# A change to a kernel

A Trainium2 kernel in raw Bass. Each change is traced through the code before it is run; then its result is given, and at the end why.

## The inputs

From the reference program:

~~~python
D_MODEL = 1024
BATCH = 1
SEQ = 1024
DEPTH = 1
MIX_WIDTH = D_MODEL
SB_HEADS = 8
SB_HEAD_DIM = 64
SB_WIDTH = SB_HEADS * SB_HEAD_DIM
SB_SCALE = SB_HEAD_DIM ** -0.5
MLA_HEADS = 4
QK_NOPE = 128
QK_ROPE = 64
V_DIM = 128
Q_LORA = 256
KV_LORA = 128
MLA_WIDTH = MLA_HEADS * V_DIM
MLA_SCALE = (QK_NOPE + QK_ROPE) ** -0.5
ROPE_BASE = 10000.0
IN_COLS = 3 * SB_WIDTH + Q_LORA + KV_LORA + QK_ROPE
D_FF = 4 * D_MODEL
BLOCK_Q = 128
NORM_EPS = 1e-6
_first_inputs = first_inputs
_narrow_inputs = first_inputs
DEPTH_2 = 2
BLOCK = 128
HEAD_DIM = 64
N_HEADS_FOX = 16
N_HEADS_DIL = 16
WIDTH_FOX = N_HEADS_FOX * HEAD_DIM
WIDTH_DIL = N_HEADS_DIL * HEAD_DIM
DIL_PATTERNS = ((128, 1), (512, 4), (2048, 16))
N_HEADS_RET = 4
RET_QK_DIM = 256
RET_V_DIM = 512
RET_CHUNK = 128
ROT_BASE = 10000.0
EPS = 1e-6
NEG = -1e30
N_EVEN = (DEPTH_2 + 1) // 2
N_ODD = DEPTH_2 // 2
EVEN_IN = 4 * WIDTH_FOX + N_HEADS_FOX + 4 * WIDTH_DIL
EVEN_MIX = WIDTH_FOX + WIDTH_DIL
f32 = jnp.float32
def setup_inputs(seed=0):
    out = dict(first_inputs(seed))
    for name, value in second_inputs(seed + 1).items():
        if name != "x":
            out[name + "_2"] = value
    return out
def setup_inputs(seed=0):
    import zlib
    import numpy as np
    out = dict(_drawn_inputs(seed))
    spreads = {}
    factors = {'even_norm_2': 8.0, 'even_b_f_2': 3.947, 'odd_norm_2': 64.0, 'final_norm_2': 7.38}
    for name, (base, spread) in spreads.items():
        noise = np.random.default_rng([zlib.crc32(name.encode()), seed]).standard_normal(out[name].shape)
        drawn = base * np.exp(spread * noise) if base else spread * noise
        out[name] = __import__('jax').numpy.asarray(drawn.astype(out[name].dtype))
    for name, factor in factors.items():
        out[name] = (out[name] * factor).astype(out[name].dtype)
    return out
~~~

## The kernel

This version passes the check below. Parts that the changes do not touch are left out, as marked.

~~~python
from contextlib import ExitStack
import numpy as np
import concourse.bass as bass
from concourse import mybir
ALU = mybir.AluOpType
ACT = mybir.ActivationFunctionType
F32 = mybir.dt.float32
FR = mybir.dt.float32r
BF16 = mybir.dt.bfloat16
I32 = mybir.dt.int32
P = 128
SEQ = 1024
D = 1024
KT = D // P
TT = SEQ // P
HALF = 512
EPS = 1e-6
NEG = -1e30
SB_HEADS, SB_DIM = 8, 64
SB_WIDTH = SB_HEADS * SB_DIM
MLA_HEADS, NOPE, ROPE, V_DIM = 4, 128, 64, 128
Q_LORA, KV_LORA = 256, 128
# ... lines 23 to 29 left out
RET_HEADS, RET_QK, RET_V = 4, 256, 512
# ... lines 31 to 37 left out
    def __init__(self, sem):
        self.sem = sem
        self.base = 0
    def at(self, v):
        return v + self.base
    def close(self, counts):
        self.base += counts
# ... lines 45 to 52 left out
    half = RET_QK // 2
# ... lines 54 to 64 left out
def program(nc, x, positions, attn_norm_g, w_in, q_a_norm_g, w_q_b, kv_a_norm_g, w_kv_b, sb_out_norm_g,
# ... lines 66 to 70 left out
    def allocator(ctx, stage):
        def sb(name, shape, dt=F32):
            return ctx.enter_context(nc.sbuf_tensor(f"{stage}_{name}", shape, dt))
        return sb
    sb0 = allocator(top, "all")
    ps = top.enter_context(nc.psum_tensor("ps", [P, 8, HALF], F32))
# ... lines 77 to 82 left out
    stored = sem("stored")
    squares = sem("squares")
    squares_dve = sem("squares_dve")
    mean_sq = sem("mean_sq")
    ln_done = sem("ln_done")
    root = sem("root")
# ... lines 89 to 91 left out
    hi_done = sem("hi_done")
    lo_done = sem("lo_done")
    w_raw = [sem(f"w_raw{i}") for i in range(5)]
    w_go = sem("w_go")
    w_hi = sem("w_hi")
    w_lo = sem("w_lo")
    w_used = sem("w_used")
    dense_done = sem("dense_done")
    dense_out = sem("dense_out")
# ... lines 101 to 117 left out
    av_done = sem("av_done")
# ... lines 119 to 124 left out
    rot_step = sem("rot_step")
    decayed = sem("decayed")
    pv_done = sem("pv_done")
    stats_done = sem("stats_done")
# ... lines 129 to 132 left out
    step_dve = sem("step_dve")
# ... lines 134 to 162 left out
    UH = sb0("u_hi", [P, KT, SEQ], FR)
    UL = sb0("u_lo", [P, KT, SEQ], FR)
# ... lines 165 to 168 left out
    ones = sb0("ones", [P, P])
    R = sb0("roots_spread", [P, SEQ])
    small = sb0("small", [P, P])
    LATENTS = (Q_LORA + KV_LORA) // P
    NGAIN = 5 * KT + LATENTS
    gain_cols = small[:, 0:NGAIN]
    sums = small[:, NGAIN:NGAIN + 4 * KT].rearrange("p (a t) -> p a t", t=TT)
# ... lines 176 to 182 left out
    flat = lambda g: g.rearrange("a n -> (a n)")
    one = lambda g: g.rearrange("a k n -> (a k) n")
# ... lines 185 to 189 left out
        def _(act):
            load_exp_and_ln()
        @block.sync
        def _(sp):
            sp.sem_inc(stored.sem, 16)
        @block.vector
        def _(dve):
            for m in h_out:
                dve.sem_inc(m.sem, 16)
            dve.sem_inc(head_out.sem, 1)
            dve.sem_inc(y_out.sem, 1)
        @block.gpsimd
        def _(pool):
            nc.gpsimd.memset(ident[:], 0.0).then_inc(step_pool.sem, 1)
            nc.gpsimd.memset(mask_causal[:], 0.0).then_inc(step_pool.sem, 1)
            nc.gpsimd.memset(mask_strict[:], 0.0).then_inc(step_pool.sem, 1)
            nc.gpsimd.memset(ones[:], 1.0)
            pool.wait_ge(step_pool.sem, step_pool.at(3))
            nc.gpsimd.affine_select(out=ident[:], in_=ident[:], compare_op=ALU.not_equal, fill=1.0, base=0,
                                    pattern=[[-1, P]], channel_multiplier=1).then_inc(step_pool.sem, 1)
            nc.gpsimd.affine_select(out=mask_causal[:], in_=mask_causal[:], compare_op=ALU.is_ge, fill=NEG,
                                    base=0, pattern=[[-1, P]], channel_multiplier=1)
            nc.gpsimd.affine_select(out=mask_strict[:], in_=mask_strict[:], compare_op=ALU.is_gt, fill=NEG,
                                    base=0, pattern=[[-1, P]], channel_multiplier=1)
            pool.wait_ge(step_pool.sem, step_pool.at(4))
            nc.gpsimd.tensor_copy(ident16[:], ident[:]).then_inc(step_pool.sem, 1)
# ... lines 216 to 219 left out
    def rstd_chain_act(act, v, ln, r):
        act.wait_ge(mean_sq.sem, mean_sq.at(1))
        nc.scalar.activation(ln, v, ACT.Ln).then_inc(ln_done.sem, 1)
        act.wait_ge(ln_done.sem, ln_done.at(1))
        nc.scalar.activation(r, ln, ACT.Exp, scale=-0.5).then_inc(root.sem, 1)
# ... lines 225 to 240 left out
    def norm_stage(stage, segments, src=None, resident=None, dest=None, in_place=False, hi=None, lo=None, save=None,
                   ahead=None, opening=True, beside=None):
        ctx = ExitStack()
        sb = allocator(ctx, stage)
# ... lines 245 to 254 left out
        ss, v, ln, r, q = (stat[:, i] for i in range(5))
# ... lines 256 to 260 left out
        block = nc.Block()
# ... lines 262 to 286 left out
            def _(pool):
                if ahead is not None:
                    w, per, unit = ahead
                    w_open_pool(pool, w)
                    for u in range(w.slots):
                        w_split(pool, w, 0, per, u, fresh=True)
                if beside is not None:
                    beside(pool)
            @block.scalar
            def _(act):
                for t in range(0, TT, 2):
                    if src is not None:
                        act.wait_ge(tile_in[t // 2].sem, tile_in[t // 2].at(16))
                    if t:
                        act.wait_ge(squares.sem, squares.at(t // 2 * ns))
                    for s, (c0, w, g) in enumerate(segments):
                        nc.scalar.activation(junk[:, c0:c0 + w], xt[:, t, c0:c0 + w], ACT.Square,
                                             accum_out=ss[:, s, t:t + 1]).then_inc(squares.sem, 1)
                rstd_chain_act(act, v, ln, r)
                if turning:
                    for t in range(TT):
                        for g in range(ng):
                            n = ng * t + g
                            act.wait_ge(turned.sem, turned.at(n + 1))
                            nc.scalar.activation(hi[place(t, g)], banks(n), ACT.Copy).then_inc(hi_done.sem, 1)
# ... lines 312 to 354 left out
            def _(pe):
                if ahead is not None:
                    w_open_pe(pe, ahead[0], opening)
                if turning:
                    for t in range(TT):
                        pe.wait_ge(normed.sem, normed.at(t + 1))
                        for g in range(ng):
                            n = ng * t + g
                            if n >= 4:
                                pe.wait_ge(lo_done.sem, lo_done.at(n - 3))
                            for c, k in enumerate(groups[g]):
                                last = nc.tensor.transpose(ps[:, n % 4, c * P:c * P + P],
                                                           xn[:, t % 2, k * P:k * P + P], ident[:])
                            last.then_inc(turned.sem, 1)
# ... lines 369 to 386 left out
    def turn_norm_stage(stage, segments, hi, lo, src=None, resident=None, save=None, ahead=None, opening=True,
                        beside=None, diagonal=None, more=(), idle=(0, 0)):
        ctx = ExitStack()
        sb = allocator(ctx, stage)
# ... lines 391 to 394 left out
        GT_ = TT // 2
# ... lines 396 to 414 left out
        block = nc.Block()
        with block:
# ... lines 417 to 438 left out
            def _(pool):
                if ahead is not None:
                    w, per, unit = ahead
                    w_open_pool(pool, w)
                    pool.wait_ge(normed.sem, normed.at(TT))
                    for u in range(w.slots):
                        w_split(pool, w, 0, per, u, fresh=True)
                if beside is not None:
                    beside(pool)
# ... lines 448 to 478 left out
            def _(dve):
# ... lines 480 to 512 left out
                def diagonals(g):
                    ss, v, ln, r, q = group_stat(g)
# ... lines 515 to 596 left out
    def turn_act(act, gain, twice=False):
        v, ln = roots[:, 2, :], roots[:, 3, :]
# ... lines 599 to 613 left out
        for half in range(2):
            last = nc.scalar.activation(R[:, half * HALF:(half + 1) * HALF], ps[:, ROOT_BANK + half, :], ACT.Copy)
        last.then_inc(spread_out.sem, 1)
    def turn_dve(dve, gain, twice=False):
# ... lines 618 to 641 left out
        if twice:
# ... lines 643 to 647 left out
            nc.vector.tensor_scalar(v, v, 1.0 / D, EPS, ALU.mult, ALU.add).then_inc(turn_mean.sem, 1)
# ... lines 649 to 667 left out
    class Slots:
        def __init__(self, parts):
            self.parts = parts
        def __getitem__(self, at):
# ... lines 672 to 681 stand in the diff
                                          for parts, t in zip((base.raw, base.hi, base.lo) if base else (0, 0, 0),
                                                              (raw, hi, lo)))
    def w_load(sp, w, it, per, u, parts):
        sp.wait_ge(w_lo.sem, w_lo.at(it * per + u + 1))
        for dst, src in parts(w.raw[:, u % w.slots, :]):
            sp.dma_start(dst, src).then_inc(w_raw[u % w.slots].sem, 16)
    def w_open_pool(pool, w):
        pool.sem_inc(w_lo.sem, w.slots)
    def w_open_low(pool):
        pool.sem_inc(w_lo.sem, LOW_UNITS)
    def w_open_pe(pe, w, opening=True):
        pe.sem_inc(w_used.sem, w.slots - (1 if opening else 0))
# ... lines 694 to 697 left out
    def w_split(pool, w, it, per, u, loads=1, fresh=False, narrow=0):
        s = u % w.slots
        uses = per // w.slots
        pool.wait_ge(w_raw[s].sem, w_raw[s].at((it * uses + u // w.slots + 1) * 16 * loads))
        if not fresh:
            pool.wait_ge(w_used.sem, w_used.at(it * per + u + 1))
        pool.sem_inc(w_go.sem, 1)
        raw, hi, lo = w.raw[:, s, :], w.hi[:, s, :], w.lo[:, s, :]
        if u < narrow:
            raw, hi, lo = apart(raw, RET_QK), together(hi, RET_QK), together(lo, RET_QK)
        nc.gpsimd.tensor_copy(hi, raw).then_inc(w_hi.sem, 1)
# ... lines 709 to 712 left out
    def w_close(w, rounds, per, opening=True):
# ... lines 714 to 730 left out
    def w_split_all(pool, w, rounds, per, ahead, narrow=0):
# ... lines 732 to 742 left out
    def turn_ident(dst, times):
        for _ in range(times):
            nc.tensor.transpose(dst, ident[:], ident[:])
    def product(dst, lhs, rhs, first, last, opens=False):
# ... lines 747 to 755 left out
    def dense_unit(w, u, dst, half, opens=False):
        tiles = w_tiles(w, u)
# ... lines 758 to 767 left out
    def out_unit(weight):
        rows = weight.rearrange("(k p) n -> p k n", p=P)
# ... lines 770 to 781 left out
    def ret_unit(weight):
        rows = weight.rearrange("(k p) n -> p k n", p=P)
        qk_w, v_w = RET_HEADS * RET_QK, RET_HEADS * RET_V
        def unit(it, u):
            if u < 4:
                a, base = u % 2, qk_w * (u // 2)
                return lambda raw: [(raw.rearrange("p (k c) -> p k c", c=RET_QK),
                                     rows[:, 4 * a:4 * a + 4, bass.ds(it * RET_QK + base, RET_QK)])]
            if u < 8:
                a = u - 4
                return lambda raw: [(raw.rearrange("p (k c) -> p k c", c=RET_V),
                                     rows[:, 2 * a:2 * a + 2, bass.ds(it * RET_V + 2 * qk_w, RET_V)])]
            return cols(weight, it * RET_V + 2 * qk_w + v_w + (u - 8) * P)
# ... lines 795 to 801 stand in the diff
        ND = 2 * per
        KN, QN, VN, RC, RS = (X[:, i, :] for i in range(5))
        NEXT = (KN, QN, VN)
        QHL, KHH, KLO = (sb(name, [P, 2, SEQ], FR) for name in ("q_hi_lo", "k_hi_hi", "k_lo"))
        V = sb("v", [P, 2, TT, P])
# ... lines 807 to 810 left out
        PT = sb("probsT", [P, RING, HALF])
# ... lines 812 to 822 stand in the diff
        O = ps[:, 6, :]
        DENSE = ps[:, 7, :]
        CYCLES = 8
        NCY = CYCLES * rounds
        STEPS = 3 * CYCLES
# ... lines 828 to 855 left out
        PIECES = [1] * STEPS
        PIECES[2] = PIECES[5] = PIECES[8] = PIECES[20] = 2
        PIECES[9] = PIECES[21] = PIECES[22] = PIECES[23] = 0
# ... lines 859 to 873 left out
        def main(hh):
# ... lines 875 to 880 stand in the diff
            def _(sp):
                sp.dma_start(pos, positions.rearrange("b s -> (b s)").partition_broadcast(P))\
                    .then_inc(step_pos.sem, 16)
                sp.dma_start(rf[:], tables["rope"]).then_inc(step_pos.sem, 16)
                for p in range(1, rounds):
                    for u in range(per):
                        w_load(sp, w, p, per, u, cols(weight, p * P + bases[u]))
                for v, unit in enumerate(low_units + latent_units):
                    w_load(sp, w, rounds + v // per, per, v % per, unit)
            @block.gpsimd
            def _(pool):
                nc.gpsimd.memset(KLO[SB_DIM:P, 0, :].bitcast(F32), 0.0).then_inc(step_pool.sem, 1)
                pool.wait_ge(step_pool.sem, step_pool.at(1))
# ... lines 894 to 911 stand in the diff
                    m = main(hh)
                    n = 2 * (2 * p + hh)
                    pool.wait_ge(dense_out.sem, dense_out.at(ND * p + 2))
# ... lines 915 to 917 left out
                    pool.sem_inc(w_go.sem, 1)
                    nc.gpsimd.tensor_copy(KHH[m, hh, :], KN[m, :]).then_inc(doubled.sem, 1)
# ... lines 920 to 928 left out
                for p in range(1, rounds):
                    split_unit(per * (p + 1))
                    split_keys(p, 0)
                    split_unit(per * (p + 1) + 1)
# ... lines 933 to 941 stand in the diff
                    n, piece = e // 4, e % 4
# ... lines 943 to 945 left out
                    tiles = w_tiles(w, u)
# ... lines 947 to 949 left out
                    if piece == 3:
                        last.then_inc(dense_done.sem, 1)
                def turn_v(p, g):
                    pe.wait_ge(dense_out.sem, dense_out.at(ND * p + ND))
# ... lines 954 to 959 left out
                def scores(long, c):
# ... lines 961 to 965 left out
                        pe.wait_ge(doubled.sem, doubled.at(2 * g + 2))
# ... lines 967 to 972 stand in the diff
                        c1 = max(min(c0 + HALF, n), c0 + 2 * P)
# ... lines 974 to 986 left out
                def weigh(h):
# ... lines 988 to 995 left out
                    for i, j in enumerate(js):
# ... lines 997 to 1002 stand in the diff
# ... lines 1003 to 1008 left out
                for h in range(3 * NCY):
# ... lines 1010 to 1018 left out
                    for e in eighths_at(h):
                        if e % 4 == 0:
                            pe.wait_ge(dense_out.sem, dense_out.at(ND * nxt + e // 4))
                            if e == 0:
                                pe.wait_ge(v_out_dve.sem, v_out_dve.at(2 * nxt))
                        eighth(nxt, e, DENSE)
                    if k == 1:
                        weigh(h - 1)
# ... lines 1027 to 1032 stand in the diff
                    u, half = n // 2, n % 2
# ... lines 1034 to 1040 left out
                    act.wait_ge(dense_done.sem, dense_done.at(ND * p + n + 1))
                    nc.scalar.activation(NEXT[u][:, half * HALF:(half + 1) * HALF], src, ACT.Copy,
                                         scale=SB_DIM ** -0.5 if u == 1 and p < rounds else 1.0)\
                        .then_inc(dense_out.sem, 1)
                def split_of(p, hh, i):
# ... lines 1046 to 1049 left out
                    act.wait_ge(dense_out.sem, dense_out.at(ND * p + 2 + 2 * i))
# ... lines 1051 to 1105 left out
                for h in range(3 * NCY):
# ... lines 1107 to 1125 left out
                    if nxt < rounds:
                        for hh, i in SPLITS.get(s, ()):
# ... lines 1128 to 1136 stand in the diff
                    g = 2 * p + hh
# ... lines 1138 to 1141 left out
                def v_rows(p, g):
                    dve.wait_ge(v_turned.sem, v_turned.at(2 * p + g + 1))
                    nc.vector.tensor_copy(V[:, p % 2, 4 * g:4 * g + 4, :],
                                          DENSE.rearrange("p (t c) -> p t c", c=P)).then_inc(v_out_dve.sem, 1)
                def later(long, c):
# ... lines 1147 to 1158 left out
                    nc.vector.tensor_tensor(r, S, r, ALU.subtract).then_inc(scores_taken.sem, 1)
                def rope_half(n):
                    i, half = divmod(n - 2 * per, 2)
                    at = slice(half * HALF, (half + 1) * HALF)
                    dve.wait_ge(dense_done.sem, dense_done.at(ND * rounds + n + 1))
# ... lines 1164 to 1211 left out
                for h in range(3 * NCY):
# ... lines 1213 to 1224 left out
                    if nxt < rounds:
                        if s == 15:
                            split_lo_of(nxt, 0)
                        if s >= STEPS - 2:
# ... lines 1229 to 1234 stand in the diff
        for n in range(UNITS - per, UNITS):
            w_raw[n % per].close(raw_ready(n))
# ... lines 1237 to 1257 left out
    def even_stage(stage, kinds, rounds, weight, bases, b_f, w, after, X):
        ctx = ExitStack()
        sb = allocator(ctx, stage)
        per = 4
        total = rounds * len(kinds)
        starts = [i * rounds for i in range(len(kinds))]
        QN, KN, VN, GN = (X[:, i, :] for i in range(4))
        NEXT = (QN, KN, VN, GN)
# ... lines 1266 to 1282 left out
        bias = X[:, 6:8, :]
# ... lines 1284 to 1291 left out
        S = [ps[:, 0:2, :].rearrange("p b c -> p (b c)"), ps[:, 2:4, :].rearrange("p b c -> p (b c)")]
        T = [ps[:, 4, :], ps[:, 5, :]]
        O = ps[:, 6, :]
        HALF_BANK = (7, 1, 3, 7, 7, 1, 3, 7)
        ND = 8
# ... lines 1297 to 1299 left out
        first = [0] + ends[:-1]
# ... lines 1301 to 1332 left out
        block = nc.Block()
        with block:
# ... lines 1335 to 1370 left out
            def _(pool):
# ... lines 1372 to 1375 left out
                def split(pair, u):
                    s = u % w.slots
                    pool.wait_ge(w_raw[s].sem, w_raw[s].at((pair * 2 + u // 2 + 1) * 16))
                    pool.wait_ge(dense_done.sem, dense_done.at(ND * pair + 2 * u - 2))
                    pool.sem_inc(w_go.sem, 1)
                    nc.gpsimd.tensor_copy(w.hi[:, s, :], w.raw[:, s, :]).then_inc(w_hi.sem, 1)
                    pool.wait_ge(w_hi.sem, w_hi.at(pair * per + u + 1))
                    nc.gpsimd.tensor_tensor(w.lo[:, s, :], w.raw[:, s, :], w.hi[:, s, :].bitcast(F32),
                                            ALU.subtract).then_inc(w_lo.sem, 1)
# ... lines 1385 to 1918 left out
    def latent_units(q_b, kv_b):
# ... lines 1920 to 1931 left out
        def nope(raw):
# ... lines 1933 to 1942 stand in the diff
        KV_ROOT = r[:, TT:2 * TT]
        QT = Q_LORA // P
# ... lines 1945 to 1950 left out
        def k_cols(h):
            at = slice(h * (NOPE + V_DIM), h * (NOPE + V_DIM) + NOPE)
# ... lines 1953 to 1959 stand in the diff
                JOBS += [("rp", it, half), ("rs", it, half)]
# ... lines 1961 to 1963 left out
        ROPES = [n for n, job in enumerate(JOBS) if job[0] in ("rp", "rs")]
# ... lines 1965 to 1971 stand in the diff
                engine.wait_ge(rot_step.sem, rot_step.at(3 * (i // 2) + i % 2 + 1))
            elif n in ON_ACT:
                engine.wait_ge(dense_out.sem, dense_out.at(ON_ACT.index(n) + 1))
            else:
                engine.wait_ge(part_done.sem, part_done.at(ON_DVE.index(n) + 1))
        def main(hh):
# ... lines 1978 to 1994 stand in the diff
                        last = nc.tensor.matmul(ps[:, SPREAD + t // 4, t % 4 * P:t % 4 * P + P], ones[:],
# ... lines 1996 to 2010 stand in the diff
                    if job == "v":
# ... lines 2012 to 2016 left out
                    else:
                        for k in range(QT):
                            lhs = q_cols(k, j) if job == "qn" else rope_cols(0 if job == "rp" else 1, j, k)
                            last = product(dst, lhs, (CH[:, k, at], CL[:, k, at]), k == 0, k == QT - 1)
# ... lines 2021 to 2032 stand in the diff
                    at = slice(half * HALF, half * HALF + HALF)
                    act.wait_ge(dense_done.sem, dense_done.at(n + 1))
                    if job == "qn":
                        ins = nc.scalar.activation(QN[:, j, at], ps[:, n % BANKS, :], ACT.Copy)
                    else:
                        ins = nc.scalar.activation(V[:, j, :], ps[:, n % BANKS, :], ACT.Copy,
                                                   scale=KV_ROOT[:, j:j + 1])
                    ins.then_inc(dense_out.sem, 1)
                def rope_hi(it):
                    act.wait_ge(rot_step.sem, rot_step.at(6 * it + 6))
                    for hh in range(2):
# ... lines 2044 to 2053 stand in the diff
                        rope_hi(1)
                act.wait_ge(spread_done.sem, spread_done.at(1))
                for half in range(2):
                    nc.scalar.activation(R[:, half * HALF:(half + 1) * HALF], ps[:, SPREAD + half, :], ACT.Copy)\
                        .then_inc(spread_out.sem, 1)
# ... lines 2059 to 2071 stand in the diff
                    at = slice(half * HALF, half * HALF + HALF)
                    n = ROPES[4 * it + 2 * half]
                    b = 6 * it + 3 * half
                    dve.wait_ge(dense_done.sem, dense_done.at(n + 1))
                    nc.vector.tensor_tensor(QR[:, at], ps[:, n % BANKS, :], RC[:, at], ALU.mult)\
                        .then_inc(rot_step.sem, 1)
                    dve.wait_ge(dense_done.sem, dense_done.at(n + 2))
# ... lines 2079 to 2083 left out
                    nc.vector.tensor_tensor(QR[:, at], QR[:, at], TR, ALU.add).then_inc(rot_step.sem, 1)
                def rope_lo(it):
                    for hh in range(2):
                        dve.wait_ge(split_hi.sem, split_hi.at(1 + 2 * it + hh + 1))
                        nc.vector.tensor_tensor(QRP[main(1 - hh), 2 * it + hh, :], QR[main(hh), :],
                                                QRP[main(hh), 2 * it + hh, :].bitcast(F32), ALU.subtract)\
                            .then_inc(split_lo.sem, 1)
# ... lines 2091 to 2100 stand in the diff
                dve.wait_ge(split_hi.sem, split_hi.at(3))
# ... lines 2102 to 2108 left out
                nc.vector.tensor_tensor(KRL, KR[:], KRH.bitcast(F32), ALU.subtract).then_inc(split_lo.sem, 1)
                for n in ON_DVE:
# ... lines 2111 to 2113 left out
                    dve.wait_ge(dense_done.sem, dense_done.at(n + 1))
                    nc.vector.tensor_tensor(KN[:, j, at], ps[:, n % BANKS, :], R[:, at], ALU.mult)\
# ... lines 2116 to 2123 stand in the diff
        spread_out.close(2)
        dense_done.close(len(JOBS))
        dense_out.close(len(ON_ACT))
        part_done.close(len(ON_DVE))
        rot_step.close(12)
# ... lines 2129 to 2141 stand in the diff
        junk, gains = R[:, 0:W], R[:, W:2 * W]
        xn = sb("xn", [P, 2, W])
        sums = sb("sums", [P, 5, TT])
        ss, v, ln, r, q = (sums[:, i, :] for i in range(5))
        SL = ps[:, 0:2, :].rearrange("p b c -> p (b c)")
        SS = ps[:, 2, :]
        T = [ps[:, 3, :], ps[:, 4, :]]
        O = [ps[:, 5, :], ps[:, 6, :]]
        TURN = ps[:, 7, :]
        CYCLES = 4
        NCY = CYCLES * MLA_HEADS
# ... lines 2153 to 2184 left out
        block = nc.Block()
        with block:
            @block.sync
            def _(sp):
                sp.dma_start(bias[:], tables["causal"]).then_inc(table_in.sem, 16)
                sp.dma_start(gains, g_sb.partition_broadcast(P)).then_inc(gain_in.sem, 16)
                of = OM.rearrange("(t p) d -> p t d", p=P)
                for i in range(4):
                    sp.dma_start(x[:, 2 * i:2 * i + 2, :], of[:, 2 * i:2 * i + 2, 0:W]).then_inc(tile_in[i].sem, 16)
# ... lines 2194 to 2417 left out
        raw, hi, lo = w.raw[:, u, :], w.hi[:, u, :], w.lo[:, u, :]
# ... lines 2419 to 2423 left out
    def out_stage(stage, ktiles, weight, residual, X, from_dram, w, ahead, before_loads=None, squared=False, save=None,
                  first_gain=None, following=None, narrow=False):
        ctx = ExitStack()
        sb = allocator(ctx, stage)
        per = ktiles // 2
# ... lines 2429 to 2437 left out
        block = nc.Block()
        with block:
            @block.sync
            def _(sp):
                if first_gain is not None:
                    sp.dma_start(first_gains[:], first_gain.partition_broadcast(P)).then_inc(gain_in.sem, 16)
                w_load_all(sp, w, 2, per, out_unit(weight), ahead)
                if following is not None:
                    sp.wait_ge(w_lo.sem, w_lo.at(2 * per + w.slots))
                    for u in range(w.slots):
                        for dst, src in following(0, u)(w.raw[:, u, :]):
                            sp.dma_start(dst, src).then_inc(w_raw[u].sem, 16)
                if save is not None:
                    rows = save.rearrange("(t p) d -> p t d", p=P)
                    for i in range(4):
                        sp.wait_ge(added.sem, added.at(2 * TT + 2 * i + 2))
                        sp.dma_start(rows[:, 2 * i:2 * i + 2, :], X[:, 2 * i:2 * i + 2, :]).then_inc(saved.sem, 16)
            @block.gpsimd
            def _(pool):
                w_split_all(pool, w, 2, per, ahead)
                if following is not None:
                    pool.wait_ge(w_lo.sem, w_lo.at(2 * per + w.slots))
                    split_following(pool, w, 0, 2 * per, 2 * per + 1, narrow)
# ... lines 2461 to 2545 left out
    def mlp_stage(stage, up, down, h, w, few, save, first_gain, following):
        ctx = ExitStack()
        sb = allocator(ctx, stage)
        GT_ = 4
        rounds = D_FF // (GT_ * P)
        per = 2 * GT_
# ... lines 2552 to 2560 left out
        block = nc.Block()
        with block:
            @block.sync
            def _(sp):
                for u in range(few.slots, w.slots):
                    for dst, src in unit(0, u)(w.raw[:, u, :]):
                        sp.dma_start(dst, src).then_inc(w_raw[u].sem, 16)
                sp.dma_start(first_gains[:], first_gain.partition_broadcast(P)).then_inc(gain_in.sem, 16)
                w_load_all(sp, w, rounds, per, unit, True)
                sp.wait_ge(w_lo.sem, w_lo.at(total + w.slots))
                for u in range(few.slots):
                    for dst, src in following(0, u)(w.raw[:, u, :]):
                        sp.dma_start(dst, src).then_inc(w_raw[u].sem, 16)
                rows = save.rearrange("(t p) d -> p t d", p=P)
                for i in range(4):
                    sp.wait_ge(added.sem, added.at(4 + 16 * (rounds - 1) + TT + 2 * i + 2))
                    sp.dma_start(rows[:, 2 * i:2 * i + 2, :], h[:, 2 * i:2 * i + 2, :]).then_inc(saved.sem, 16)
# ... lines 2578 to 2717 left out
    def retention_stage(stage, weight, w, after, X):
        ctx = ExitStack()
        sb = allocator(ctx, stage)
        per = 12
# ... lines 2722 to 2725 left out
        rows = sb("rows", [P, 2, SEQ])
# ... lines 2727 to 2729 left out
        V = sb("v", [P, TT, RET_V])
# ... lines 2731 to 2738 left out
        S = [ps[:, 0:2, :].rearrange("p b c -> p (b c)"), ps[:, 2:4, :].rearrange("p b c -> p (b c)")]
        block = nc.Block()
        with block:
            @block.sync
            def _(sp):
                sp.dma_start(COS[:], tables["ret_cos"]).then_inc(gain_in.sem, 16)
                sp.dma_start(SIN[:], tables["ret_sin"]).then_inc(gain_in.sem, 16)
                w_load_all(sp, w, RET_HEADS, per, ret_unit(weight), True)
                sp.wait_ge(w_lo.sem, w_lo.at(RET_HEADS * per + w.slots))
                for u in range(w.slots):
                    for dst, src in after(0, u)(w.raw[:, u, :]):
                        sp.dma_start(dst, src).then_inc(w_raw[u].sem, 16)
                sp.wait_ge(stored.sem, stored.at(16 * 2))
                rows_load(sp, ROWS)
# ... lines 2753 to 3020 left out
        stats_done.close(3 * TT * R_)
        newton.close(4 * TT * R_)
# ... lines 3023 to 3031 stand in the diff
    residual = ExitStack()
# ... lines 3033 to 3046 stand in the diff
    KRH, KRL = UL[:, 4, :], UL[:, 5, :]
    mla = ExitStack()
    sbm = allocator(mla, "latent0")
# ... lines 3050 to 3058 stand in the diff
                    hi=UH[:, KT // 2:, :], lo=UL[:, KT // 2:, :], ahead=(w, KT // 2, out_unit(one(w_o))), idle=(10, 14))
    out_stage("wo", KT, one(w_o), x2, X, False, w, True, squared=True, following=mlp_unit(one(w_up), one(w_down)))
    held, w4 = weights_for("mlp", 4, w)
# ... lines 3062 to 3094 left out
~~~

## The check

Each version is built for the chip and then run in the instruction-level simulator with its race detector on. The run must end, and the outputs must be finite and agree with the reference within bounds. A version can fail by a data race, a semaphore race, a deadlock, NaN or inf, wrong values, a read of memory that it has not written, or a refusal by the build. The simulator fills memory that was never written with NaN and refuses most reads of bytes that still belong to an earlier tile. The race detector takes semaphore waits and drains, with what follows from them, as order. Queue order serves between TensorE's matmuls and transposes, except in the row-tile case below; on another engine it does not order a compute instruction's write after an earlier compute instruction's read, whatever the distance. It also counts as data races, when nothing orders them, two engines on one PSUM bank and 32-partition quadrant, reads included; two matmuls from different row tiles of one tiling mode into one bank and quadrant; and two Pool instructions in which different Q7 cores both read or both write the same 16 partitions, the cores being counted from each operand's start partition. A wait on an engine's compute instruction covers its earlier compute instructions. Most reads of SBUF or PSUM bytes last written under another tensor's name are refused, padding included.

## Change 1, to the kernel above

~~~diff
--- before.py
+++ after.py
@@ -672,10 +672,10 @@
             rows, s, columns = at
             return self.parts[s][rows, columns]
     class Weights:
-        def __init__(self, sb, slots, base=None):
+        def __init__(self, sb, slots, base=None, sb_raw=None):
             old = base.slots if base else 0
             self.slots = slots
-            raw = sb("w_raw", [P, slots - old, SEQ])
+            raw = (sb_raw or sb)("w_raw", [P, slots - old, SEQ])
             hi = sb("w_hi", [P, slots - old, SEQ], FR)
             lo = sb("w_lo", [P, slots - old, SEQ], FR)
             self.raw, self.hi, self.lo = (Slots((parts.parts if base else []) + [t[:, s, :] for s in range(slots - old)])
@@ -795,7 +795,12 @@
         return unit
     LOW_UNITS = 5
     LATENT_UNITS = 3
-    def stick_stage(stage, rounds, weight, bases, w, low_units, latent_units, latent_kv, X, KR):
+    EARLY = 2
+    LATENT_PIECES = [(0, 0), (1, 0), (0, 1), (1, 1), (2, 0), (2, 1)]
+    def latent_gain(k):
+        return gain_cols[:, 5 * KT + k:5 * KT + k + 1]
+    SUMS_AT = slice(3 * P, 3 * P + LATENTS * TT)
+    def stick_stage(stage, rounds, weight, bases, w, low_units, latent_units, X, KR, CH, CL, PIECES_OF):
         ctx = ExitStack()
         sb = allocator(ctx, stage)
         per = 3
@@ -812,11 +817,13 @@
         Y = X[:, 7, :].rearrange("p (t c) -> p t c", t=TT)
         rf = sb("rf", [P, 2])
         TMP = sb("rope_part", [P, HALF])
+        SQ = V[:, 0, :, :].rearrange("p t c -> p (t c)")
         ang, turns = ZL[:, 0, :], ZL[:, 1, :]
         A, B = RL[:, 0, :], RL[:, 1, :]
         pos = PL[:, 0, :].bitcast(I32)
         UNITS = per * rounds + LOW_UNITS + LATENT_UNITS
         ROPE_HALVES = range(2 * per, 2 * LOW_UNITS)
+        QT = Q_LORA // P
         SL = [ps[:, 0:2, :].rearrange("p b c -> p (b c)"), ps[:, 2:4, :].rearrange("p b c -> p (b c)")]
         SS = ps[:, 4, :]
         T = ps[:, 5, :]
@@ -875,6 +882,15 @@
             return slice(hh * SB_DIM, (hh + 1) * SB_DIM)
         def following(h):
             return h // STEPS + 1
+        def piece_hi(act, k, half):
+            at = slice(half * HALF, half * HALF + HALF)
+            nc.scalar.activation(CH[:, k, at], NEXT[k][:, at], ACT.Copy, scale=latent_gain(k)).then_inc(hi_done.sem, 1)
+        def piece_lo(dve, i, k, half):
+            at = slice(half * HALF, half * HALF + HALF)
+            dve.wait_ge(hi_done.sem, hi_done.at(i + 1))
+            nc.vector.scalar_tensor_tensor(out=CL[:, k, at], in0=NEXT[k][:, at], scalar=latent_gain(k),
+                                           in1=CH[:, k, at].bitcast(F32), op0=ALU.mult, op1=ALU.subtract)\
+                .then_inc(lo_done.sem, 1)
         block = nc.Block()
         with block:
             @block.sync
@@ -894,18 +910,16 @@
                 nc.gpsimd.memset(KLO[0:SB_DIM, 1, :].bitcast(F32), 0.0).then_inc(step_pool.sem, 1)
                 pool.wait_ge(step_pool.sem, step_pool.at(2))
                 done = [per]
-                def split(n, hi, lo):
+                def split_unit(n):
+                    pool.wait_ge(dense_done.sem, dense_done.at(2 * (n - per) + 2))
                     pool.wait_ge(w_raw[n % per].sem, w_raw[n % per].at(raw_ready(n)))
-                    raw = w.raw[:, n % per, :]
+                    raw, hi, lo = w.raw[:, n % per, :], w.hi[:, n % per, :], w.lo[:, n % per, :]
                     pool.sem_inc(w_go.sem, 1)
                     nc.gpsimd.tensor_copy(hi, raw).then_inc(w_hi.sem, 1)
                     done[0] += 1
                     pool.wait_ge(w_hi.sem, w_hi.at(done[0]))
                     nc.gpsimd.tensor_tensor(lo, raw, hi.bitcast(F32), ALU.subtract).then_inc(w_lo.sem, 1)
                     pool.wait_ge(w_lo.sem, w_lo.at(done[0] + w.slots))
-                def split_unit(n):
-                    pool.wait_ge(dense_done.sem, dense_done.at(2 * (n - per) + 2))
-                    split(n, w.hi[:, n % per, :], w.lo[:, n % per, :])
                 def split_keys(p, hh):
                     if p >= rounds:
                         return
@@ -933,9 +947,16 @@
                     split_keys(p, 1)
                     split_unit(per * (p + 1) + 2)
                 first = per * (rounds + 1)
-                for n in (first, first + 1, first + 3, first + 4):
+                for n in (first, first + 1):
                     split_unit(n)
-                split(first + 2, *latent_kv)
+                pool.wait_ge(dense_out.sem, dense_out.at(ND * rounds + ND))
+                pool.wait_ge(av_done.sem, av_done.at(STEPS * (rounds - 1)))
+                for k in range(LATENTS):
+                    if k:
+                        pool.wait_ge(stats_done.sem, stats_done.at(k))
+                    nc.gpsimd.tensor_tensor(SQ, NEXT[k], NEXT[k], ALU.mult).then_inc(squares.sem, 1)
+                for n in (first + 3, first + 4):
+                    split_unit(n)
             @block.tensor
             def _(pe):
                 def eighth(p, e, dst):
@@ -967,6 +988,8 @@
                     before = c - 2 if long else c - 1
                     if before >= 0:
                         pe.wait_ge(scores_taken.sem, scores_taken.at(index(long, before) + 1))
+                    if not long and c >= NCY - QT:
+                        sums(c - (NCY - QT))
                     qt = rows_of(long, c)
                     S, at, n = scores_of(long, c), slice(qt * P, qt * P + P), width(long, c)
                     for c0 in range(0, n, HALF):
@@ -997,6 +1020,13 @@
                         last = nc.tensor.matmul(O[:, at:at + SB_DIM], PT[:, h % RING, i * P:i * P + P],
                                                 V[:, p % 2, j, main(hh)], start=j == 0, stop=j == qt)
                     last.then_inc(av_done.sem, 1)
+                def sums(k):
+                    pe.wait_ge(squares.sem, squares.at(k + 1))
+                    for t in range(TT):
+                        at = SUMS_AT.start + k * TT + t
+                        last = nc.tensor.matmul(SS[:, at:at + 1], SQ[:, t * P:t * P + P], ones[:, 0:1],
+                                                start=True, stop=True)
+                    last.then_inc(stats_done.sem, 1)
                 for e in range(4 * ND):
                     eighth(0, e, ps[:, e // 4, :])
                 pe.wait_ge(dense_out.sem, dense_out.at(ND))
@@ -1027,6 +1057,8 @@
                     if nxt < rounds and h % STEPS >= STEPS - 2:
                         turn_v(nxt, h % STEPS - (STEPS - 2))
                 weigh(3 * NCY - 1)
+                sums(QT)
+                turn_ident(DENSE[:, 0:P], 8)
             @block.scalar
             def _(act):
                 def take_half(p, n, src):
@@ -1128,9 +1160,11 @@
                             split_of(nxt, hh, i)
                     if s == 3 and h >= STEPS:
                         store(h // STEPS - 1)
+                act.wait_ge(dense_done.sem, dense_done.at(ND * rounds + 2 * LOW_UNITS))
+                for k, half in PIECES_OF[:EARLY]:
+                    piece_hi(act, k, half)
                 rows_out(NCY - 1)
                 store(rounds - 1)
-                act.wait_ge(stored.sem, stored.at(32 * rounds))
             @block.vector
             def _(dve):
                 def split_lo_of(p, hh):
@@ -1229,6 +1263,9 @@
                             v_rows(nxt, s - (STEPS - 2))
                         if s == STEPS - 1:
                             split_lo_of(nxt, 1)
+                for i, (k, half) in enumerate(PIECES_OF[:EARLY]):
+                    piece_lo(dve, i, k, half)
+        squares.close(LATENTS)
         w_lo.close(UNITS + w.slots)
         w_used.close(w.slots)
         w_hi.close(UNITS)
@@ -1933,10 +1970,9 @@
             v = raw.rearrange("p (k h c) -> p k h c", k=2, c=NOPE)
             return [(v[:, k, :, :], of[:, k, :, 0:NOPE]) for k in range(2)]
         return [lambda raw: [(raw, kv_b)], rope, nope]
-    def heads_stage(stage, C, CH, CL, rope_w, nope_w, kv_w, KR, RC, RS, QR, TR, QN, KN, QRP, KRH, KRL, V):
+    def heads_stage(stage, C, CH, CL, rope_w, nope_w, kv_raw, kv_w, KR, RC, RS, QR, TR, QN, KN, QRP, KRH, KRL, V):
         ctx = ExitStack()
         sb = allocator(ctx, stage)
-        SQ = sb("squares", [P, LATENTS, SEQ])
         stat = sb("stat", [P, 3, 2 * TT])
         v, ln, q = (stat[:, i, :] for i in range(3))
         r = latent_roots
@@ -1953,7 +1989,7 @@
             return tuple(W_[:, at] for W_ in kv_w)
         def v_cols(W_):
             return W_.rearrange("p (h c) -> p h c", c=NOPE + V_DIM)[:, :, NOPE:]
-        PIECES = [(0, 0), (1, 0), (0, 1), (1, 1), (2, 0), (2, 1)]
+        PIECES = LATENT_PIECES
         JOBS = []
         for it in range(2):
             for half in range(2):
@@ -1965,7 +2001,7 @@
         ON_ACT = [n for n, job in enumerate(JOBS) if job[0] in ("qn", "v")]
         ON_DVE = [n for n, job in enumerate(JOBS) if job[0] == "kn"]
         BANKS = 5
-        SPREAD, SUMS = 5, 7
+        SPREAD, SUMS = 5, ps[:, 4, SUMS_AT]
         def wait_taken(engine, n):
             if n in ROPES:
                 i = ROPES.index(n)
@@ -1978,17 +2014,15 @@
             return slice(hh * ROPE, (hh + 1) * ROPE)
         block = nc.Block()
         with block:
+            @block.gpsimd
+            def _(pool):
+                pool.wait_ge(w_raw[(LOW_UNITS + 3 * SB_HEADS // 2) % 3].sem, w_raw[(LOW_UNITS + 3 * SB_HEADS // 2) % 3].at(0))
+                pool.sem_inc(w_go.sem, 1)
+                nc.gpsimd.tensor_copy(kv_w[0], kv_raw).then_inc(w_hi.sem, 1)
+                pool.wait_ge(w_hi.sem, w_hi.at(0))
+                nc.gpsimd.tensor_tensor(kv_w[1], kv_raw, kv_w[0].bitcast(F32), ALU.subtract).then_inc(w_lo.sem, 1)
             @block.tensor
             def _(pe):
-                def sums_of_squares():
-                    pe.wait_ge(squares.sem, squares.at(LATENTS))
-                    for s, tiles in enumerate((range(QT), range(QT, LATENTS))):
-                        for t in range(TT):
-                            for k in tiles:
-                                last = nc.tensor.matmul(ps[:, SUMS, s * TT + t:s * TT + t + 1],
-                                                        SQ[:, k, t * P:t * P + P], ones[:, 0:1],
-                                                        start=k == tiles[0], stop=k == tiles[-1])
-                    last.then_inc(stats_done.sem, 1)
                 def spread():
                     pe.wait_ge(turn_scaled.sem, turn_scaled.at(TT))
                     for t in range(TT):
@@ -1996,15 +2030,16 @@
                                                 R[:, t * P:t * P + P], start=True, stop=True)
                     last.then_inc(spread_done.sem, 1)
                 for n, (job, j, half) in enumerate(JOBS):
-                    if n == 4:
-                        sums_of_squares()
                     if n == ON_DVE[0]:
                         spread()
+                    if n == BANKS - 1:
+                        pe.wait_ge(mean_sq.sem, mean_sq.at(1))
                     if n >= BANKS:
                         wait_taken(pe, n - BANKS)
                     dst = ps[:, n % BANKS, :]
                     at = slice(half * HALF, half * HALF + HALF)
                     if job in ("kn", "v"):
+                        pe.wait_ge(w_lo.sem, w_lo.at(0))
                         pe.wait_ge(lo_done.sem, lo_done.at(len(PIECES)))
                     else:
                         pe.wait_ge(lo_done.sem, lo_done.at(2 * half + 2))
@@ -2021,12 +2056,11 @@
                     last.then_inc(dense_done.sem, 1)
             @block.scalar
             def _(act):
-                for k, half in PIECES:
+                for k, half in PIECES[EARLY:]:
                     at = slice(half * HALF, half * HALF + HALF)
-                    nc.scalar.activation(CH[:, k, at], C[:, k, at], ACT.Copy,
-                                         scale=gain_cols[:, 5 * KT + k:5 * KT + k + 1]).then_inc(hi_done.sem, 1)
-                for k in range(LATENTS):
-                    nc.scalar.activation(SQ[:, k, :], C[:, k, :], ACT.Square).then_inc(squares.sem, 1)
+                    nc.scalar.activation(CH[:, k, at], C[:, k, at], ACT.Copy, scale=latent_gain(k))\
+                        .then_inc(hi_done.sem, 1)
+                rstd_chain_act(act, v, ln, r)
                 nc.scalar.activation(KRH, KR[:], ACT.Copy).then_inc(split_hi.sem, 1)
                 def take(n):
                     job, j, half = JOBS[n]
@@ -2044,10 +2078,6 @@
                         nc.scalar.activation(QRP[main(hh), 2 * it + hh, :], QR[main(hh), :], ACT.Copy)\
                             .then_inc(split_hi.sem, 1)
                 rope_hi(0)
-                act.wait_ge(mean_sq.sem, mean_sq.at(1))
-                nc.scalar.activation(ln, v, ACT.Ln).then_inc(ln_done.sem, 1)
-                act.wait_ge(ln_done.sem, ln_done.at(1))
-                nc.scalar.activation(r, ln, ACT.Exp, scale=-0.5).then_inc(root.sem, 1)
                 for i, n in enumerate(ON_ACT[:2 * MLA_HEADS]):
                     take(n)
                     if i == 2:
@@ -2059,13 +2089,21 @@
                 act.wait_ge(newton.sem, newton.at(4))
                 for n in ON_ACT[2 * MLA_HEADS:]:
                     take(n)
+                act.wait_ge(stored.sem, stored.at(0))
             @block.vector
             def _(dve):
-                for i, (k, half) in enumerate(PIECES):
+                dve.wait_ge(stats_done.sem, stats_done.at(LATENTS))
+                nc.vector.tensor_scalar(q[:, 0:TT], SUMS[:, 0:TT], 1.0 / Q_LORA, EPS, ALU.mult, ALU.add)                    .then_inc(step_dve.sem, 1)
+                nc.vector.tensor_scalar(v[:, TT:2 * TT], SUMS[:, QT * TT:LATENTS * TT], 1.0 / KV_LORA, EPS, ALU.mult,
+                                        ALU.add)
+                dve.wait_ge(step_dve.sem, step_dve.at(1))
+                nc.vector.scalar_tensor_tensor(out=v[:, 0:TT], in0=SUMS[:, TT:QT * TT], scalar=1.0 / Q_LORA,
+                                               in1=q[:, 0:TT], op0=ALU.mult, op1=ALU.add).then_inc(mean_sq.sem, 1)
+                for i, (k, half) in enumerate(PIECES[EARLY:]):
                     at = slice(half * HALF, half * HALF + HALF)
-                    dve.wait_ge(hi_done.sem, hi_done.at(i + 1))
+                    dve.wait_ge(hi_done.sem, hi_done.at(EARLY + i + 1))
                     nc.vector.scalar_tensor_tensor(out=CL[:, k, at], in0=C[:, k, at],
-                                                   scalar=gain_cols[:, 5 * KT + k:5 * KT + k + 1],
+                                                   scalar=latent_gain(k),
                                                    in1=CH[:, k, at].bitcast(F32), op0=ALU.mult, op1=ALU.subtract)\
                         .then_inc(lo_done.sem, 1)
                 def rope(it, half):
@@ -2091,10 +2129,6 @@
                 rope(0, 0)
                 rope(0, 1)
                 rope_lo(0)
-                dve.wait_ge(stats_done.sem, stats_done.at(1))
-                nc.vector.tensor_scalar(v[:, 0:TT], ps[:, SUMS, 0:TT], 1.0 / Q_LORA, EPS, ALU.mult, ALU.add)
-                nc.vector.tensor_scalar(v[:, TT:2 * TT], ps[:, SUMS, TT:2 * TT], 1.0 / KV_LORA, EPS, ALU.mult,
-                                        ALU.add).then_inc(mean_sq.sem, 1)
                 rstd_chain_dve(dve, v, r, q)
                 nc.vector.tensor_scalar(Q_SCALE, r[:, 0:TT], MLA_SCALE, None, ALU.mult)
                 nc.vector.tensor_scalar(NEG_Q_SCALE, r[:, 0:TT], -MLA_SCALE, None, ALU.mult)
@@ -2116,8 +2150,8 @@
                         .then_inc(part_done.sem, 1)
         hi_done.close(len(PIECES))
         lo_done.close(len(PIECES))
-        squares.close(LATENTS)
-        stats_done.close(1)
+        step_dve.close(1)
+        stats_done.close(LATENTS)
         rstd_close()
         turn_scaled.close(TT)
         spread_done.close(1)
@@ -2129,13 +2163,12 @@
         split_hi.close(5)
         split_lo.close(5)
         ctx.close()
-    def latent_stage(stage, QN, KN, QRP, KRH, KRL, V, rows, x, g_sb):
+    def latent_stage(stage, QN, KN, QRP, KRH, KRL, V, rows, x, g_sb, bias):
         ctx = ExitStack()
         sb = allocator(ctx, stage)
         PL, PS = sb("probs_long", [P, 2, SEQ]), sb("probs_short", [P, 2, HALF])
         RING = 3
         PT = sb("probsT", [P, RING, HALF])
-        bias = sb("bias", [P, SEQ])
         stat = sb("stat", [P, 4, MLA_HEADS * TT])
         top_, nb, tot, inv = (stat[:, i, :] for i in range(4))
         W = SB_WIDTH
@@ -3023,9 +3056,9 @@
         stored.close(16 * R_)
         rows_close()
         ctx.close()
-    def weights_for(stage, slots, base=None):
+    def weights_for(stage, slots, base=None, raw_ctx=None):
         ctx = ExitStack()
-        return ctx, Weights(allocator(ctx, stage), slots, base)
+        return ctx, Weights(allocator(ctx, stage), slots, base, raw_ctx and allocator(raw_ctx, stage))
     bases = [SB_WIDTH, 0, 2 * SB_WIDTH]
     even_bases = [[i * WIDTH for i in range(4)], [DIL_BASE + i * WIDTH for i in range(4)]]
     kept, few = weights_for("kept", 2)
@@ -3033,14 +3066,16 @@
     X = residual.enter_context(nc.sbuf_tensor("residual_1", [P, TT, D], F32))
     rope_rows = ExitStack()
     KR = rope_rows.enter_context(nc.sbuf_tensor("k_rope", [P, SEQ], F32))
-    held, w = weights_for("sb", 3, few)
+    held, w = weights_for("sb", 3, few, rope_rows)
     turn_norm_stage("n1", [(0, D, flat(attn_norm_g))], src=x2, hi=UH, lo=UL, ahead=(w, 3, pair_unit(one(w_in), bases)),
                opening=False, more=((D, flat(mlp_norm_g)), (D, final_norm_g), (D, flat(even_norm)), (D, flat(odd_norm)),
                      (Q_LORA, flat(q_a_norm_g)), (KV_LORA, flat(kv_a_norm_g))))
     latent_kv = UH[:, LATENTS, :], UL[:, LATENTS, :]
+    CH, CL = UH[:, 0:LATENTS, :], UL[:, 0:LATENTS, :]
     stick_stage("sb", SB_HEADS // 2, one(w_in), bases, w, low_rank_units(one(w_in)),
-                latent_units(one(w_q_b), one(w_kv_b)), latent_kv, X, KR)
+                latent_units(one(w_q_b), one(w_kv_b)), X, KR, CH, CL, LATENT_PIECES)
     held.close()
+    kv_raw = w.raw[:, 2, :]
     w = few
     RC, RS, QR, TR = (X[:, i, :] for i in range(3, 7))
     QRP = UH[:, KT // 2:, :]
@@ -3050,9 +3085,9 @@
     QN = sbm("qn", [P, MLA_HEADS, SEQ])
     KN = sbm("kn", [P, MLA_HEADS, SEQ])
     V = sbm("v", [P, TT, MLA_HEADS * V_DIM])
-    heads_stage("heads", X[:, 0:LATENTS, :], UH[:, 0:LATENTS, :], UL[:, 0:LATENTS, :], (w.hi[:, 0, :], w.lo[:, 0, :]),
-                (w.hi[:, 1, :], w.lo[:, 1, :]), latent_kv, KR, RC, RS, QR, TR[:, 0:HALF], QN, KN, QRP, KRH, KRL, V)
-    latent_stage("mla", QN, KN, QRP, KRH, KRL, V, X[:, :, SB_WIDTH:], X[:, :, 0:SB_WIDTH], flat(sb_out_norm_g))
+    heads_stage("heads", X[:, 0:LATENTS, :], CH, CL, (w.hi[:, 0, :], w.lo[:, 0, :]),
+                (w.hi[:, 1, :], w.lo[:, 1, :]), kv_raw, latent_kv, KR, RC, RS, QR, TR[:, 0:HALF], QN, KN, QRP, KRH, KRL, V)
+    latent_stage("mla", QN, KN, QRP, KRH, KRL, V, X[:, :, SB_WIDTH:], X[:, :, 0:SB_WIDTH], flat(sb_out_norm_g), KR)
     mla.close()
     rope_rows.close()
     turn_norm_stage("no", [(0, SB_WIDTH, flat(mla_out_norm_g))], resident=X[:, :, SB_WIDTH:],
~~~

### Trace

1. Hunks in order.
   - `Weights`: the raw tensor may come from another allocator.
   - Stick signature: new constants `EARLY = 2`, `LATENT_PIECES`, `latent_gain`, `SUMS_AT` (columns 384..407).
   - `SQ` is a view of `V[:, 0]`.
   - `piece_hi`/`piece_lo` write `CH`/`CL` and raise `hi_done`/`lo_done`.
   - Pool: splits 15 and 16, then three squares (`squares`), then splits 18 and 19. Split 17 leaves the stage.
   - PE: `sums(k)` into bank 4, `turn_ident` into bank 7.
   - ACT: two early pieces; the `stored` wait goes. DVE: two early low pieces. `squares.close(3)`.
   - Heads: `SQ` and the PE sums go, a Pool block splits kv, the mean comes from bank 4, `step_dve` is used, `stats_done.close(3)`, and the `stored` wait arrives.
   - Latent: `bias` becomes `KR`. Main program: `rope_rows` holds the slot 2 raw tensor.

2. Unit numbers. `per` = 3 and rounds = 4, so UNITS = 12+5+3 = 20 and `first` = 15. Units 15 and 16 are the last low units; 17 is kv_b (slot 2), 18 is rope (slot 0), 19 is nope (slot 1). Heads takes rope from slot 0 and nope from slot 1, which agrees. The Pool index in heads is (5+12)%3 = 2, the slot of unit 17.

3. Does skipping split 17 break the counts? `done` starts at 3, and splits 3..16, 18 and 19 bring it to 19. Load n waits for `w_lo.at(n+1)`, of which 3 is the opening, so load 19 needs 17 splits, units 0..16. Those come before the squares. `w_lo.close(23)` counts 3+20, so one increment is still owed at the end of stick. Heads supplies it, and `w_lo.at(0)` is exactly the value after it. `w_hi.at(0)` works the same way after `close(UNITS)`. `w_raw[2].at(0)` is `raw_ready(17)`, because the closing loop runs over units 17..19. No other engine raises `w_hi` or `w_lo` in heads.

4. Does the raw tensor live until the heads read? `held.close()` frees only slot 2's hi and lo. The raw tensor is in `rope_rows`, closed after `mla.close()`. Allocation order is `KR`, raw, hi, lo, so the frees nest. The name stays the same for DMA write and Pool read. Space: heads gains 4 KiB and loses 12 KiB of squares; latent gains 4 KiB and loses the 4 KiB bias.

5. `SQ` over `V[:, 0]`. The last round is p = 3, parity 1. The last readers of parity 0 are the weighs of p = 2, steps 48..71. Pool waits `av_done.at(24*3)` = 72, which covers them and, through them, the DVE writes. `v_rows` runs only for `nxt < rounds`. `V` is F32 and 8*128 = 1024 columns. For k = 1 and 2, Pool waits `stats_done.at(k)` before overwriting.

6. Source of the squares. `dense_out.at(24+6)` means that all six latent halves sit in `NEXT[0..2]` = X rows 0..2, with scale 1 at p = rounds. `split_keys` read `KN` on half partitions through other Q7 cores, but `split_unit` ends with `pool.wait_ge(w_lo.sem, ...)` between, which orders those reads.

7. Can PE's `sums(0)` deadlock? It waits for square 1, which needs `dense_out` 30, splits 15 and 16, and `av_done` 72. Splits 15 and 16 need `dense_done` 26 and 28. PE must have issued eighths 0..23 of the last round before short score c = 30. That score belongs to cycle 6 of 8 in the round, near step 18 less the lookahead. All 40 eighths of the tail must fit within 24 steps, about 25 by step 15. The exact `eighths_at` and the score prefetch are left out. Printed lines show no cycle: square 1 does not depend on short score 30 or later. `sums(1)` needs square 2, which needs only `stats_done` 1.

8. Bank 4 use. Before `sums(0)` PE waits for `scores_taken` of short c = 29, whose last reader is the DVE subtraction, so no other engine is in the bank. `start=True` clears written-bits only, and each column is a complete one-matmul group, as the Trainium skill's PSUM page describes: data outside the output stays. Score 30 then writes `c1 = max(min(c0+HALF, n), c0+2*P)` columns. Columns 384.. survive if short rows of the last two cycles are not row 3. `rows_of` is left out; a descending row order gives rows 1 and 0, at most 256 columns. An ascending order would overwrite them, but no printed line shows it.

9. `sums(QT)` follows `weigh(95)`, whose inputs come after all score reads of c = 31. Then `turn_ident(DENSE[:, 0:P], 8)` writes bank 7. Has DVE finished `rope_half(9)` there? PE holds no direct wait for it. `weigh(95)` waits on work of the last step, and `PIECES` leaves steps 21..23 free of dense work in the printed base schedule, so rope half 9 should precede the DVE work behind the last probabilities. A wait on a DVE instruction covers its earlier ones. The exact step is left out; this stays a residual risk.

10. Early pieces. `CH`/`CL` overlay UH/UL rows 0..2, which dense matmuls read. ACT waits `dense_done.at(24+10)`, all dense halves. Does this order ACT's own `NEXT` writes before its reads? PE waited `dense_out` 30 before half 6, so `dense_done` 34 carries it. `piece_lo` waits `hi_done.at(i+1)`, which covers UL too. Heads continues at `EARLY+i+1`, giving 3..6, and closes 6. PE's `lo_done.at(2)`, 4 and 6 match the order of pieces.

11. Mean in heads. `SUMS[:, 0:8]` and `[8:16]` are the query tiles and `[16:24]` is kv. The scalar-tensor-tensor takes one PSUM input and `q` from SBUF, which is legal for VectorE. `q` is read after `step_dve.at(1)`. The kv mean is earlier on DVE than the `mean_sq` increment, so it is covered. PE waits `mean_sq` at n = 4, before bank 4 is first written. ACT's chain waits for DVE, and DVE's first wait is already met by stick, so there is no cycle. DVE later waits for `hi_done`, which ACT issues before that chain.

12. kv weights. `kv_w` is UH/UL row 3, apart from CH rows 0..2 and QRP rows 4... PE waits `w_lo.at(0)` before kn and v. The block boundary orders it after the dense matmuls.

13. Moved `stored` wait. The final store reads `Y` = X row 7; heads writes X rows 5 and 6 and other tensors. The DRAM rows are read in latent, after ACT's `stored.at(0)` in heads. `KR` is last read in heads and refilled by DMA in latent with the causal table, under one tensor name and shape [P, SEQ].

14. Weighing: all printed counts agree. The riskiest new access is the sums block in bank 4, closed against readers by the `scores_taken` wait and against heads by `pe.wait_ge(mean_sq.sem, mean_sq.at(1))`. The unseen row order and the unordered-looking `turn_ident` leave some doubt, a bank 7 race being the likelier fault. The forecast is that the version should pass.

Verdict before the run: it passes the check (chance of passing: 73 in 100).

### Result

The version failed with a data race.

~~~text
PsumBankConflict: PSUM bank conflict (core 0): PE WRITE(ps) and the earlier DVE READ(ps) both use PSUM bank 7, partitions 0-31, and nothing orders them: the earlier instruction is DVE instruction #274 and engine PE is only synchronized with DVE instructions through #273.
Prior Instruction I-4312 : DVE TensorTensor wait:S[rot_step]>=1 out=[dt.float32@sb_rope_part_set:[[512, 128], [1, 512]]] in=[dt.float32@ps_set+3584:[[4096, 128], [1, 512]], dt.float32@residual_1_set+4608:[[8192, 128], [1, 512]]] op=AluOpType.mult  update:S[dense_out]++1
Current Instruction I-2745 :  PE Matmult out=[dt.float32@ps_set+3584:[[4096, 128], [1, 128]]] in=[dt.float32@all_ident_set:[[128, 128], [1, 128]], dt.float32@all_ident_set:[[128, 128], [1, 128]]] start_tensor_calc=True stop_tensor_calc=True is_transpose=True tile_size=(128, 128) tile_position=(0, 0) 
~~~

## Trying a fix

Step 9 left this open: PE's `turn_ident` write to bank 7 meets DVE instruction #274, likely the read of `rope_half(9)`, while PE is synchronized only through #273. That read raises `dense_out`, so PE must wait for its last count, 24 + 10 = 34.

~~~diff
--- before.py
+++ after.py
@@ -1059,4 +1059,5 @@
                 weigh(3 * NCY - 1)
                 sums(QT)
+                pe.wait_ge(dense_out.sem, dense_out.at(ND * rounds + 2 * LOW_UNITS))
                 turn_ident(DENSE[:, 0:P], 8)
             @block.scalar
~~~

The increment on the reported DVE read now precedes the transposes. All ten dense halves are already issued by PE, and DVE needs nothing from `turn_ident`, so no cycle should arise. The count 34 assumes one increment per half, as the printed waits by `e // 4` suggest; a smaller true count would deadlock. A fault later in the heads stage, not yet reached, remains possible. Chance of passing: 85 in 100.

The patched version passed the check.

The pass confirms that `dense_out` reaches 34 and that this wait orders the transposes after the reported read; the patched version was not run on a chip. The patch cures the fault and keeps the whole change, giving up only the freedom of `turn_ident` to start before that read. The message settles the "likely": the second input starts at element 4608 of `residual_1`, which is row 4, column 512, the second half of `RS`, as `rope_half(9)` takes it. "PE must wait" is too strong: the transposes could also go to columns 0 to 127 of bank 4, a bank that `sums(QT)` has just written in other columns; this was not run.

## Why change 1 failed

The deciding rule is in the check's text and on the Trainium skill's PSUM page: a PE write and a DVE read of one bank and quadrant must be ordered. Before the change `weigh(3 * NCY - 1)` was PE's last work in the stage, so nothing followed half 9 into bank 7 until the block had ended. That page reports a hardware error and mostly wrong data for colliding readers, so on a chip the fault is real whenever the two accesses overlap in time.

The trace in hindsight. Step 9 went wrong. It asked the right question and noted "PE holds no direct wait for it". It then kept only "a residual risk", on the ground that "rope half 9 should precede the DVE work behind the last probabilities". The message refutes that ground: PE's waits, those of `weigh(95)` included, reach DVE only through #273, and the read of half 9 is #274.

That inference used the base `PIECES`, whose entries sum to 24 eighths. Step 7 had already counted 40 in the tail, so the base schedule cannot be that round's, and nothing printed shows its steps 21..23 free. No wait was quoted for the order on DVE.

The printed guard in PE's loop, before `eighth(nxt, e, DENSE)`, shows how far PE's own printed waits on `dense_out` reach. Its largest value is 24 + 9 = 33, one short of the release of half 9. ACT's added `dense_done` wait of 34 shows only that PE wrote half 9, not that DVE read it.

Step 14 named a bank 7 race as the likelier fault, yet forecast a pass with no line closing it. Its "riskiest new access", the sums in bank 4, also stands in the patched version. The row order doubted in step 8 did no harm in the simulator.

To carry over. When a change adds a PE write, even a dummy transpose, to a PSUM bank, look for a wait, direct or through another engine, that orders it after the last access of another engine to that bank and quadrant. The guard of the last regular write covers only the content before it.
